# A transformer layer: attention and convolution mixer, then feed-forward, with adaptive norms

A Trainium2 kernel in Tile, and a series of changes to it. Each change is traced through the code, then its result is given.

Apart from the `preload_act_table_set` call and the `dbg` DMAs, the kernel records every operation as an `Op` in `Plan`, and `Plan.op` adds an edge when a new access overlaps an earlier, not yet issued one and one of the two writes. `issue` simulates PE, ACT, DVE, POOL and SP with a cost model and emits the operations in order of their simulated start times. A first stage projects the inputs, runs attention row by row through `pbuf` and PSUM banks, interleaves convolution tiles, and forms the mixer output and `norm2` for two halves of 512 tokens. A second stage, after `first.close()`, runs the feed-forward block over four chunks of eight hidden tiles, with thirty first-half hidden tiles precomputed in the DRAM tiles `d_hid`. Matrix operands are split into a high and a low part, and `mm3` accumulates three products in one PSUM bank.

## The inputs

The reference program's inputs, by name, type and shape:

~~~text
x: float32 [1, 1024, 1024]
c: float32 [1, 1024]
w_in: float32 [1, 1024, 2840]
q_norm: float32 [1, 64]
k_norm: float32 [1, 64]
cmp_pe_k: float32 [1, 32, 64]
cmp_w1_k: float32 [1, 2048, 256]
cmp_w2_k: float32 [1, 256, 64]
cmp_pe_v: float32 [1, 32, 64]
cmp_w1_v: float32 [1, 2048, 256]
cmp_w2_v: float32 [1, 256, 64]
rel_bias: float32 [32, 8]
conv_w: float32 [1, 3, 512]
w_out: float32 [1, 1024, 1024]
norm1: float32 [1, 1024]
norm2: float32 [1, 1024]
w_ada: float32 [1, 1024, 6144]
b_ada: float32 [1, 6144]
w_ff1: float32 [1, 1024, 4096]
w_ff2: float32 [1, 4096, 1024]
~~~

## The kernel

This version passes the check below. Parts that the changes do not touch are left out, as marked.

~~~python
from contextlib import ExitStack, contextmanager
import heapq
import numpy as np
import concourse.bass as bass
import concourse.tile as tile
from concourse import mybir
from concourse._compat import with_exitstack
F = mybir.dt.float32
R = mybir.dt.float32r
AF = mybir.ActivationFunctionType
ALU = mybir.AluOpType
PSUM = bass.MemoryType.PSUM
DRAM = bass.MemoryType.DRAM
T = 1024
D = 1024
NH = 8
HD = 64
NCMP = 63
EPS = 1e-6
NEG = -1e30
FROW = T + 127
EROW = 255
TROW = FROW + EROW
KC0 = 64
KW0 = KC0 + T
GELU_C = 0.7978845608028654
S_ = np.s_
def f32(ap):
    return ap.bitcast(F)
class Op:
    __slots__ = ("alts", "idx", "preds", "succs", "nbytes", "past", "end", "group", "port", "weight")
    def __init__(self, alts, idx, nbytes):
        self.alts, self.idx, self.nbytes = alts, idx, nbytes
        self.preds, self.succs, self.past, self.end = set(), [], [], None
class Plan:
    PASSES = 8
    LAT = {("ACT", "ACT"): 150, ("ACT", "DVE"): 142, ("ACT", "PE"): 260, ("ACT", "POOL"): 159,
           ("DVE", "ACT"): 128, ("DVE", "DVE"): 127, ("DVE", "PE"): 254, ("DVE", "POOL"): 155,
           ("PE", "ACT"): 197, ("PE", "DVE"): 196, ("PE", "PE"): 0, ("PE", "POOL"): 220,
           ("POOL", "ACT"): 180, ("POOL", "DVE"): 170, ("POOL", "PE"): 203, ("POOL", "POOL"): 102}
    def __init__(self, tc):
        self.tc, self.nc = tc, tc.nc
        self.eng = {"PE": self.nc.tensor, "ACT": self.nc.scalar, "DVE": self.nc.vector,
                    "POOL": self.nc.gpsimd, "SP": self.nc.sync}
        self.ops, self.mem, self.scratch = [], {}, set()
        self.group, self.ahead = "", {}
        self.free = {e: 0.0 for e in self.eng}
    @staticmethod
    def _mask(ap):
        dims = [tuple(d) for d in ap.ap]
        off = ap.offset
        if ap.space == PSUM:
            return {0: (0, 1, 1)}
        if ap.space == DRAM:
            quads, f0 = (0,), off
        else:
            ps, pn = dims[0]
            p0, f0 = divmod(off, ps)
            quads, dims = range(p0 // 32, (p0 + pn - 1) // 32 + 1), dims[1:]
        m = 1
        for s, n in sorted(dims):
            if s == 0 or n == 1:
                continue
            r, have = m, 1
            while have < n:
                k = min(have, n - have)
                r |= r << (s * k)
                have += k
            m = r
        e = (f0, f0 + m.bit_length(), m << f0)
        return {q: e for q in quads}
    @staticmethod
    def _hit(a, b):
        for q in a:
            if q in b:
                x, y = a[q], b[q]
                if x[0] < y[1] and y[0] < x[1] and x[2] & y[2]:
                    return True
        return False
    @staticmethod
    def _covers(a, b):
        for q in b:
            if q not in a:
                return False
            x, y = a[q], b[q]
            if y[0] < x[0] or x[1] < y[1] or y[2] & ~x[2]:
                return False
        return True
    def op(self, alts, outs, ins, nbytes=0, port=(), weight=1):
        o = Op(alts, len(self.ops), nbytes)
        o.weight = weight
        o.port = port
        o.group = self.group
        for aps, wr in ((ins, False), (outs, True)):
            for ap in aps:
                if not hasattr(ap, "tensor"):
                    continue
                key = ap.tensor.name
                if ap.space == DRAM and key not in self.scratch:
                    continue
                m = self._mask(ap)
                log = self.mem.setdefault(key, [])
                for po, pm, pw in log:
                    if (wr or pw) and po is not o and self._hit(m, pm):
                        if po.end is None:
                            o.preds.add(po)
                        else:
                            o.past.append((po, *po.end))
                if wr:
                    log[:] = [e for e in log if e[0] is o or not self._covers(m, e[1])]
                log.append((o, m, wr))
        self.ops.append(o)
        return o
    def _lat(self, o, s, eo, es):
        return 920.0 if o.nbytes else 120.0 if s.nbytes else self.LAT[eo, es]
    def _longest(self):
        way = {}
        for o in reversed(self.ops):
            e = o.alts[0][0]
            way[o] = min(a[1] for a in o.alts) + (o.nbytes / 360 + 650 if o.nbytes else 0) + max(
                (way[s] + self._lat(o, s, e, s.alts[0][0]) for s in o.succs), default=0)
        return way
    def _forward(self, prio):
        ops = self.ops
        prio = [prio[o] for o in ops]
        npred, ready = {o: len(o.preds) for o in ops}, {o: {a[0]: max((t + self._lat(p, o, e, a[0]) for p, e, t in o.past), default=0.0) for a in o.alts} for o in ops}
        free = dict(self.free)
        heaps, pend = ({e: [] for e in self.eng} for _ in range(2))
        done, order, hw, dma, last, cold, port = bytearray(len(ops)), [], 0.0, 0.0, self.free["PE"], 0.0, 0.0
        def push(o):
            for i, (e, _, _) in enumerate(o.alts):
                heapq.heappush(pend[e], (ready[o][e], prio[o.idx], o.idx, i))
        def arrive(e, t):
            h, p = heaps[e], pend[e]
            while p and p[0][0] <= t:
                _, pr, idx, i = heapq.heappop(p)
                if not done[idx]:
                    heapq.heappush(h, (pr, idx, i))
# ... lines 139 to 141 left out
        while len(order) < len(ops):
# ... lines 143 to 156 left out
            if e in ("DVE", "POOL") and port > t:
# ... lines 158 to 163 left out
                for x in held:
                    heapq.heappush(h, x)
                if first is None:
                    free[e] = min(port, pend[e][0][0]) if pend[e] and pend[e][0][0] > t else port
                    continue
                _, idx, i = first
# ... lines 170 to 174 left out
            done[idx] = 1
            if not o.nbytes:
                if e == "PE":
                    if t - last > 2500:
                        cold = t + 4000
                    cost *= 2 if t < cold else 1
                    last = t + cost
                end = free[e] = t + cost
            else:
                if e == "SP":
                    hw = max(hw, t) + cost
                    start = hw + 650
                else:
                    free[e] = t + cost
                    start = t + cost + 660
                end = dma = max(dma, start) + o.nbytes * o.weight / 360.0
                end += 1000.0
                if e == "SP":
                    free[e] = max(t + 50, hw - cost, dma - 2500)
            order.append((t, o, i, end))
            for s in o.succs:
                for c in ready[s]:
                    ready[s][c] = max(ready[s][c], end + self._lat(o, s, e, c))
                npred[s] -= 1
                if not npred[s]:
                    push(s)
        return order
    def _backward(self, order):
        on = {o: ("DMA" if o.nbytes else o.alts[i][0], o.alts[i][0], o.alts[i][1]) for _, o, i, _ in order}
        prio = {o: -end for _, o, _, end in order}
        res = [*self.eng, "DMA"]
        nsucc, ready, fin = {o: len(o.succs) for o in self.ops}, {o: 0.0 for o in self.ops}, {}
        free = {e: 0.0 for e in res}
        heaps, pend = ({e: [] for e in res} for _ in range(2))
        for o in self.ops:
            if not nsucc[o]:
                heapq.heappush(pend[on[o][0]], (0.0, prio[o], o.idx))
        while len(fin) < len(self.ops):
            best = None
            for e in res:
                h, p = heaps[e], pend[e]
                while p and p[0][0] <= free[e]:
                    heapq.heappush(h, heapq.heappop(p)[1:])
                t = free[e] if h else p[0][0] if p else None
# ... lines 219 to 234 left out
    def issue(self):
        for o in self.ops:
            for p in o.preds:
                p.succs.append(o)
        way, best = self._longest(), None
        for _ in range(self.PASSES):
            order = self._forward({o: -way[o] - self.ahead.get(o.group, 0.0) for o in self.ops})
            span = max(x[3] for x in order)
            if best is None or span < best[0]:
                best = span, order
            way = self._backward(order)
        self.span = best[0]
        with self.tc.manual_schedule():
            for _, o, i, _ in sorted(best[1], key=lambda x: (x[0], x[1].idx)):
                o.alts[i][2]()
        for t, o, i, end in best[1]:
            e = o.alts[i][0]
            o.end = e, end
            self.free[e] = max(self.free[e], t + 500 if o.nbytes else end)
        self.ops = []
    @staticmethod
    def _n(ap):
        n = 1
        for _, k in list(ap.ap)[1:]:
            n *= k
        return n
    @staticmethod
    def _ps(*aps):
        return any(a.space == PSUM for a in aps)
    def mm(self, out, a, b, start, stop):
        n, m = self._n(out), self._n(a)
        c = max(0.4375 * n + 3, 58.0)
        if a.dtype == F and n > 128:
            c *= 4
        self.op([("PE", c, lambda: self.nc.tensor.matmul(out, a, b, start=start, stop=stop))], [out], [a, b])
    def pet(self, out, a, ident):
        self.op([("PE", 110.0, lambda: self.nc.tensor.transpose(out, a, ident))], [out], [a, ident])
    def act(self, out, a, func, bias=None, scale=1.0, accum=None):
        c = 0.833 * self._n(a) + (53 if self._ps(a) else 93)
        kw, ins, outs = {"scale": scale}, [a], [out]
        if bias is not None:
            kw["bias"] = bias
        for x in (bias, scale):
            if hasattr(x, "tensor"):
                c += 93
                ins.append(x)
        if accum is not None:
            kw["accum_out"] = accum
            outs.append(accum)
            c += 94
        self.op([("ACT", c, lambda: self.nc.scalar.activation(out, a, func, **kw))], outs, ins)
    def copy(self, out, a, engs=("ACT",)):
        n, ps, alts = self._n(a), self._ps(a, out), []
        for e in engs:
            if e == "ACT":
                alts.append((e, 0.833 * n + (53 if ps else 93), lambda: self.nc.scalar.copy(out, a)))
            elif e == "DVE":
                alts.append((e, (1.04 if ps else 0.52) * n + 68, lambda: self.nc.vector.tensor_copy(out, a)))
            else:
                alts.append((e, 0.833 * n + 174, lambda: self.nc.gpsimd.tensor_scalar(out, a, 1.0, 0.0, ALU.mult, ALU.add)))
        self.op(alts, [out], [a], port=("POOL",) if ps else ("DVE", "POOL"))
    def tt(self, out, a, b, op, engs=("DVE",)):
        n, alts = self._n(out), []
        for e in engs:
            if e == "DVE":
                alts.append((e, 1.04 * n + 68, lambda: self.nc.vector.tensor_tensor(out, a, b, op)))
            else:
                alts.append((e, 2.11 * n + 148, lambda: self.nc.gpsimd.tensor_tensor(out, a, b, op)))
        self.op(alts, [out], [a, b], port=("POOL",) if self._ps(a, b) else ("DVE", "POOL"))
    def sub(self, out, a, b, engs=("DVE",)):
        self.tt(out, a, b, ALU.subtract, engs)
    def stt(self, out, a, s, b, op0, op1, accum=None):
        kw = {} if accum is None else {"accum_out": accum}
        ptr = hasattr(s, "tensor")
        self.op([("DVE", 1.04 * self._n(out) + 68 + 61 * ptr, lambda: self.nc.vector.scalar_tensor_tensor(out, a, s, b, op0, op1, **kw))],
                [out] + ([accum] if accum is not None else []), [a, b] + ([s] if ptr else []), port=() if self._ps(a, b) else ("DVE",))
# ... lines 311 to 323 left out
    def ttr(self, out, a, b, init, accum):
        ins = [a, b] + ([init] if hasattr(init, "tensor") else [])
        self.op([("DVE", 1.04 * self._n(out) + 75, lambda: self.nc.vector.tensor_tensor_reduce(
            out, a, b, 1.0, init, ALU.add, ALU.max, accum))], [out, accum], ins)
    def recip(self, out, a):
        self.op([("DVE", 8.3 * self._n(out) + 62, lambda: self.nc.vector.reciprocal(out, a))], [out], [a])
    def dvt(self, out, a):
        self.op([("DVE", 1.04 * self._n(out) + 68, lambda: self.nc.vector.transpose(out, a))], [out], [a])
    def zero(self, ap, v=0.0, eng="POOL"):
        e = {"POOL": self.nc.gpsimd, "DVE": self.nc.vector}[eng]
        self.op([(eng, 0.6 * self._n(ap) + 68, lambda: e.memset(ap, v))], [ap], [])
    def dma(self, out, a, q="SP"):
        n = 4
        for _, k in out.ap:
            n *= k
        e = self.eng[q]
        c = 1040.0 if q == "POOL" else 475.0 if a.space == DRAM else 650.0
        within = a.space != DRAM and out.space != DRAM
        self.op([(q, c, lambda: e.dma_start(out=out, in_=a))], [out], [a], nbytes=n, weight=2 if within else 1)
class Rot:
    def __init__(self, tiles):
        self.t, self.i = list(tiles), 0
    def __call__(self):
        self.i += 1
        return self.t[(self.i - 1) % len(self.t)]
class Region:
    def __init__(self, t, lo, hi):
        self.t, self.at, self.hi = t, lo, hi
    def __call__(self, *shape, parts=128, dtype=None):
        n = int(np.prod(shape))
        assert self.at + n <= self.hi, (self.at, n, self.hi)
        ap = self.t[0:parts, self.at:self.at + n]
        self.at += n
        if dtype is not None:
            ap = ap.bitcast(dtype)
        if len(shape) > 1:
            names = "abcd"[:len(shape)]
            ap = ap.rearrange(f"p ({' '.join(names)}) -> p {' '.join(names)}", **dict(zip(names, shape)))
        return ap
    def rot(self, n, *shape, parts=128, dtype=None):
        return Rot([self(*shape, parts=parts, dtype=dtype) for _ in range(n)])
H0, H1, WR, RAN = 0, 8192, 16384, 16384 + 11328
AHEAD = {}
FA1N, FA2N = 13316, 10752
NFF = 30
@with_exitstack
def hymba_layer(ctx: ExitStack, tc: tile.TileContext, xT, cT, w_first, w_cols, w_vg, w_ada, w_ada2, b_ada,
                norm1, norm2, qn, kn, pe, cw1, cw2, conv_w, rel_bias, onehot, ident_c, pair_c, w_out,
                w_ff1, w_ff2, out, dbg=None):
    nc = tc.nc
    P = Plan(tc)
    P.ahead = AHEAD
    mult, add, subt, amax, amin = ALU.mult, ALU.add, ALU.subtract, ALU.max, ALU.min
    EW = ("DVE",)
    def pool(stack, name, side="left", space=None):
        kw = {"space": space} if space else {"side": side}
        if space != DRAM:
            kw["reuse_waits"] = "tile"
        return stack.enter_context(tc.tile_pool(name=name, bufs=1, **kw))
    @contextmanager
    def group(name):
        was, P.group = P.group, name
        yield
        P.group = was
    def mm3(ps, w, h, wsl, hsl, start, stop):
        P.mm(ps, w[0][wsl], h[0][hsl], start, False)
        P.mm(ps, w[0][wsl], h[1][hsl], False, False)
        P.mm(ps, w[1][wsl], h[0][hsl], False, stop)
    dram = pool(ctx, "dram", space=DRAM)
    def dtile(name, *shape):
        t = dram.tile(list(shape), F, name=name)
        P.scratch.add(t.tensor.name)
        return t
    d_conv = [[dtile(f"d_conv{j}{i}", 128, 512) for i in range(2)] for j in range(4)]
    d_q = [[dtile(f"d_q{p}{i}", 2, 128, 2, 2, 256) for i in range(2)] for p in range(4)]
    d_k = [dtile(f"d_k{g}", 128, KW0 + T) for g in range(2)]
    d_v = [dtile(f"d_v{g}", 128, 8, 2, 128) for g in range(2)]
    d_hid = [dtile(f"d_hid{j}", 128, 512) for j in range(NFF)]
    d_row = dtile("d_row", NH, TROW)
    d_tab = [dtile(f"d_tab{i}", 128, TROW) for i in range(NH)]
    const = pool(ctx, "const")
    def ctile(name, *shape, dtype=F):
        return const.tile([128, *shape], dtype, name=name)
    bones = ctile("bones", 128, dtype=R)
    mod, bad = ctile("mod", 48), ctile("bad", 48)
    n1, n2, a1, a2, c1, ct, sl = (ctile(n, 8) for n in ("n1", "n2", "a1", "a2", "c1", "ct", "sl"))
    qnr, qns, knr, kns, eps, one = (ctile(n, 1) for n in ("qnr", "qns", "knr", "kns", "eps", "one"))
    cvw = ctile("cvw", 4, 3)
    gates = ctile("gates", 8, 24)
    vc = [ctile(f"vc{g}", 128, dtype=R) for g in range(2)]
    mx_r, nm_r, den_r, cf_r = (Rot([ctile(f"{n}{i}", 3) for i in range(8)]) for n in ("mx", "nm", "den", "cf"))
    keep = pool(ctx, "keep")
    RA = keep.tile([128, RAN], R, name="RA")
    FA1 = keep.tile([128, FA1N], F, name="FA1")
    first = ctx.enter_context(ExitStack())
    FA2 = pool(first, "first", side="right").tile([128, FA2N], F, name="FA2")
    psp = pool(first, "ps", space=PSUM)
    sc_t = [psp.tile([128, 512], F, name=f"sc{i}") for i in range(4)]
    fa_t = [psp.tile([128, 512], F, name=f"fa{i}") for i in range(2)]
    po_t, stb = psp.tile([128, 512], F, name="po"), psp.tile([128, 512], F, name="stb")
    ident, qpair = FA2[:, FA2N - 640:FA2N - 512], RA[:, RAN - 128:]
    nc.scalar.preload_act_table_set("natural_log_exp_and_others")
    h = [[Region(RA, H0 + 8192 * hf + 4096 * i, H0 + 8192 * hf + 4096 * i + 4096)(8, 512) for i in range(2)] for hf in range(2)]
    h0 = h[0]
    stage = Rot([FA1[:, FA1N - 1024:FA1N - 512], FA1[:, FA1N - 512:], FA2[:, FA2N - 512:]])
    fregion = Region(RA, WR, WR + 3328)
    fw_r = fregion.rot(2, 2, 576)
    sh_r, sl_r = fregion.rot(1, 512), fregion.rot(1, 512)
    def rsqrt_neg2(y, t, ms):
        P.act(t, ms, AF.Ln, bias=eps[0:t.shape[0]])
        P.act(y, t, AF.Exp, scale=-0.5)
        P.act(t, y, AF.Square)
        P.stt(t, ms, EPS, t, add, mult)
        P.stt(y, t, -3.0, y, add, mult)
        return y
    def add_square(c, sq, acc, x, engs=EW):
        if c == 0:
            P.act(acc, x, AF.Square)
        else:
            P.act(sq, x, AF.Square)
            P.tt(acc, acc, sq, add, engs)
    def weights(src, rot):
        ws, w = stage().rearrange("p (k n) -> p k n", k=4), rot()
        wh, wl = (w[:, i, 0:512].rearrange("p (k n) -> p k n", k=4) for i in range(2))
        P.dma(ws, src)
        P.copy(wh, ws, ("ACT", "POOL"))
        P.sub(wl, ws, f32(wh), EW)
        return wh, wl
# ... lines 452 to 461 left out
    def ada(j, wa, s):
        P.dma(wa, w_ada[j])
        P.stt(wa, wa, 1.0, s, mult, mult, accum=mod[:, j:j + 1])
    def ada_cols(j0, n, stage, acc, bank):
        for k in range(8):
            wa = stage()[:, 0:128 * n]
# ... lines 468 to 568 left out
    def put_k(i, hf, a):
        t, hi = normed(a, kns, bones), nh_r()
        P.copy(hi, t, ("ACT", "DVE"))
        for g in range(2):
            r = slice(g * 64, g * 64 + 64)
            ks = ks_r()
            P.copy(ks[0:64], f32(hi[r]), ("ACT", "POOL"))
            P.sub(ks[64:128], t[r], f32(hi[r]), EW)
            c = (KC0, KW0)[i] + 512 * hf
            P.dma(d_k[g][:, c:c + 512], ks)
    def put_q(p, hf, a):
        t = normed(a, qns, qpair)
        hi, lo = ks_r(), ks_r()
        P.copy(hi.bitcast(R), t, ("ACT", "DVE"))
        P.sub(lo, t, hi, EW)
        for i, src in enumerate((hi, lo)):
            for s in range(2):
                dst = d_q[p][hf][:, s * 64:s * 64 + 64, :, i].rearrange("m d h t -> (d h) m t")
                P.dma(dst, src.rearrange("p (m t) -> p m t", m=2))
    def project(c, put, hfs=(1, 0), banks=banks, rot=fw_r):
        a = {hf: banks() for hf in hfs}
        for kk in range(2):
            w = weights(w_cols[c][:, 4 * kk:4 * kk + 4], rot)
            for hf in hfs:
                for k in range(4):
                    mm3(a[hf], w, h[hf], S_[:, k], S_[:, 4 * kk + k], kk + k == 0, kk == 1 and k == 3)
        for hf in hfs:
            put(hf, a[hf])
    def raws(i):
        for hf in range(2):
            for g in range(2):
                r, c = slice(64 * g, 64 * g + 64), 512 * hf
                P.copy(craws[i][0:64, g, c:c + 512], acc[i][hf][r], ("ACT", "DVE"))
                f = 1 - hf
                P.copy(craws[i][64:128, g, c - 1 + f:c + 511], acc[i][hf][r, f:512], ("ACT", "DVE"))
    def compress(i):
        craw, cpe = craws[i], cpe_r()
        P.dma(cpe, pe[i])
        a = cbanks()
        for q in range(8):
            A, Ah, Al = cA_r(), cAh_r(), cAl_r()
            for mq in range(2):
                m = 2 * q + mq
                P.ts(A[:, mq].rearrange("p (g n) -> p g n", g=2), craw[:, :, 2 * m:2 * m + 16 * 62 + 1:16],
# ... lines 613 to 619 left out
            for mq in range(2):
                m = 2 * q + mq
                P.mm(a[0:126], Ah[:, mq], wh[:, mq].rearrange("p a n -> p (a n)"), m == 0, False)
                P.mm(a[0:126, 0:256], Al[:, mq], wh[:, mq, 0], False, m == 15)
        x, z, t = cx, cz, ctm
        P.copy(t, a[0:126, 256:512])
        P.tt(x, a[0:126, 0:256], t, add)
        P.act(z, x, AF.Square)
        P.ts(z, z, -2.0 * GELU_C * 0.044715, -2.0 * GELU_C, mult, add)
# ... lines 629 to 683 left out
        def load(kk):
            w = fw_r.t
            hi = RA[:, WR:WR + 1120].rearrange("p (k n) -> p k n", k=4)
            lo = RA[:, WR + 1120:WR + 2240].rearrange("p (k n) -> p k n", k=4)
            for i in range(2):
                ws = vgs_r().rearrange("p (k n) -> p k n", k=2)
                P.dma(ws, w_vg[:, 4 * kk + 2 * i:4 * kk + 2 * i + 2])
                P.copy(hi[:, 2 * i:2 * i + 2], ws)
                P.sub(lo[:, 2 * i:2 * i + 2], ws, f32(hi[:, 2 * i:2 * i + 2]), EW)
            return hi, lo
# ... lines 694 to 716 left out
    def spread_tab(hd, lo, hi):
        P.dma(d_tab[hd][:, lo:hi], bass.AP(tensor=d_row.tensor, offset=d_row.offset + hd * TROW + lo, ap=[[0, 128], [1, hi - lo]]))
# ... lines 719 to 755 left out
    PB = 2 * (64 + T - 128 + 640) + 2 * (64 + T + 640)
# ... lines 757 to 771 left out
    def prow(w):
        if pb[0] + w > PB:
            pb[0] = 0
        pb[0] += w
        return pbuf[:, pb[0] - w:pb[0]]
# ... lines 777 to 790 left out
    def load_kv(g, full):
        kall, kw0, _, vt, *_ = half1 if full else half0
        n = T if full else 512
        for c0, c1, at in ((0, KW0 + T, 0),) if full else ((0, KC0 + 512, 0), (KW0, KW0 + 512, kw0)):
            P.dma(kall[:, at:at + c1 - c0], d_k[g][:, c0:c1], "POOL")
        P.dma(vt[:, 0:n // 128].rearrange("p t b d -> p (t b d)"), d_v[g][:, 0:n // 128].rearrange("p t b d -> p (t b d)"), "POOL")
    def row(hp, m, qp, hl, q):
        qt = 2 * m + qp
        tt, te, tg = tabs[2 * hp + hl]
        kall, kw0, _, vt, sc_r = half1 if m >= 2 else half0
        nf, w0 = 128 * (qt + 1), max(0, qt - 4)
        nw = 128 * (qt - w0 + 1)
        s = prow(64 + nf + nw)
        mx, nm, den, cf = mx_r(), nm_r(), den_r(), cf_r()
        tab0, te0 = 896 - 128 * qt, 64 + nf
        cmp = (64, tg[:, 56 - 8 * qt:120 - 8 * qt], 0, 0)
        def full(a, b):
            return b - a, tt(tab0 + a, tab0 + b), 64 + a, 1
        if qt in (3, 7):
            jobs = [([(KC0 + a, 512)], [full(a, a + 512)]) for a in range(0, nf, 512)]
            last = [(0, 64)], [cmp]
        else:
            n0 = min(nf, 448)
            jobs = [([(0, 64 + n0)], [cmp, full(0, n0)])]
            last = ([(512, nf - n0)], [full(n0, nf)]) if nf > n0 else ([], [])
        if qt >= 4:
            jobs.append(([(kw0 + 128 * w0 + 128, 512)], [(512, tt(512, 1024), te0 + 128, 2)]))
            te_ = [(kw0 + 128 * w0, 128)], [(128, te, te0, 2)]
            if sum(n for _, n in last[0]) <= 384:
                last = last[0] + te_[0], last[1] + te_[1]
            else:
                jobs.append(te_)
        else:
            jobs.append(([(kw0, nw)], [(nw, tt(tab0, tab0 + nw), te0, 2)]))
        seen = set()
        for mms, sums in jobs + [last]:
            if not mms:
                continue
            a, c = sc_r(), 0
            for k0, n in mms:
                for i in range(2):
                    P.mm(a[:, c:c + n], q[:, hl, i, qp * 128:qp * 128 + 128], kall[:, k0:k0 + n], i == 0, i == 1)
                c += n
            c = 0
            for n, tab, ro, br in sums:
                P.ttr(s[:, ro:ro + n], a[:, c:c + n], tab, mx[:, br:br + 1] if br in seen else 2 * NEG, mx[:, br:br + 1])
                seen.add(br)
                c += n
        P.ts(nm, mx, -1.0, -0.1 * NEG, mult, amin, engs=EW)
        rs = [slice(0, 64), slice(64, 64 + nf), slice(64 + nf, 64 + nf + nw)]
        for br in (1, 2, 0):
            P.act(s[:, rs[br]], s[:, rs[br]], AF.Exp, bias=nm[:, br:br + 1], accum=den[:, br:br + 1])
        P.ts(den, den, 1e-30, 0.0, amax, add, engs=EW)
        P.recip(cf, den)
        P.tt(cf, cf, gates[:, qt, (2 * hp + hl) * 3:(2 * hp + hl) * 3 + 3], mult, EW)
        for br in (1, 2, 0):
            P.ts(s[:, rs[br]], s[:, rs[br]], cf[:, br:br + 1], 0.0, mult, add, engs=("POOL", "ACT"))
        vF, vW = ([vt[:, k, b] for k in range(qt + 1)] for b in range(2))
        return [(s[:, rs[1]][:, 128 * k:128 * k + 128], vF[k]) for k in range(qt + 1)] + \
            [(s[:, rs[0]], vc[hp // 2][0:64])] + \
            [(s[:, rs[2]][:, 128 * (k - w0):128 * (k - w0) + 128], vW[k]) for k in range(w0, qt + 1)]
    def pv(oo, blocks):
        parts = [b for b in blocks if b[0].shape[-1] == 128]
        parts = [[b for b in blocks if b[0].shape[-1] < 128]] + [parts[i:i + 4] for i in range(0, len(parts), 4)]
        for gi, part in enumerate(parts):
            n, w = 128 * len(part), part[0][0].shape[-1]
            tp, hi, lo = tp_r()[0:w, 0:n], hl_r()[0:w, 0:n], hl_r()[0:w, 0:n]
            for i, (p, _) in enumerate(part):
                P.pet(tp[:, 128 * i:128 * i + 128], p, ident)
            P.copy(hi, tp)
            P.sub(lo, tp, f32(hi))
            for i, (_, v) in enumerate(part):
                c = slice(128 * i, 128 * i + 128)
                P.mm(oo, v, hi[:, c], gi + i == 0, False)
                P.mm(oo, v, lo[:, c], False, gi == len(parts) - 1 and i == len(part) - 1)
    def products(groups, rot, h):
        for group in groups:
            acc = [fa_r() for _ in group]
            for kk in range(2):
                for (src, _), a in zip(group, acc):
                    w = weights(src[:, 4 * kk:4 * kk + 4], rot)
                    for k in range(4):
                        mm3(a, w, h, S_[:, k], S_[:, 4 * kk + k], kk + k == 0, kk == 1 and k == 3)
                    yield
            for (_, done), a in zip(group, acc):
                done(a)
    def conv_tile(j, banks):
        for s in range(3):
            acc = [banks() for _ in range(2)]
            for kk in range(2):
                w = weights(w_cols[5 + 3 * j + s][:, 4 * kk:4 * kk + 4], fw0_r)
                for hf in range(2):
                    for k in range(4):
                        mm3(acc[hf], w, h[hf], S_[:, k], S_[:, 4 * kk + k], kk + k == 0, kk == 1 and k == 3)
            for hf, a in enumerate(acc):
                z, t1 = z_t[hf], t1_t[hf]
                if s == 0:
                    P.copy(cg_t[hf], a)
# ... lines 889 to 900 left out
    def conv_fills():
        banks = Rot([*fa_t, sc_t[3]])
        for j in range(4):
            with group(f"conv{j}"):
                conv_tile(j, banks)
            for i in ((0, 1), (2, 3), (4, 5), ())[j]:
                with group(f"ada{i}"):
                    ada_cols(16 + 4 * i, 4, ada_r, ada_acc, banks())
            yield
    def load_mix(hf, k, t, hi, lo):
        if k < 4:
            P.dma(t, d_conv[k][hf])
        else:
            t = at0[k - 4]
        P.copy(hi, t, ("ACT", "DVE"))
        P.sub(lo, t, f32(hi), EW)
    def out_proj(rot, mix, banks, done):
        for c in range(8):
            a = banks()
            for kk in range(2):
                w = weights(w_out[c][:, 4 * kk:4 * kk + 4], rot)
                for k in range(4):
                    mm3(a, w, mix, S_[:, k], S_[:, 4 * kk + k], kk + k == 0, kk == 1 and k == 3)
            done(c, a)
    def norm2_apply(k, t, x, y, h2):
        P.tt(t, x, y, mult, EW)
        P.act(t, t, AF.Identity, bias=mod[:, 24 + k:25 + k], scale=a2[:, k:k + 1])
        P.copy(h2[0][:, k], t, ("DVE", "ACT"))
        P.sub(h2[1][:, k], t, f32(h2[0][:, k]), EW)
    def first_half():
        (ca, t2), (ta, tb) = cg_t, t1_t
        t_r = Rot([z[:, 0:512] for z in z_t] + [t2, tb])
        def done(c, a):
            x = x1h[c]
            P.dma(x, xT[c, :, 0:512])
            P.stt(x, a, mod[:, 16 + c:17 + c], x, mult, add)
            add_square(c, ta, ca, x)
        tmp = Rot([ca, ta, tb])
        for k in range(8):
            load_mix(0, k, tmp(), h0[0][:, k], h0[1][:, k])
        tiles = [(w_out[c], lambda a, c=c: done(c, a)) for c in range(8)]
        yield from products([tiles[0:2], *([t] for t in tiles[2:6]), tiles[6:8]], fwx_r, h0)
        P.zero(f32(bones), 1.0 / 1024)
        P.dma(n2, norm2)
        P.ts(a2, mod[:, 32:40], 1.0, -0.5, add, mult)
        P.tt(a2, a2, n2, mult)
        st = fa_r()
        P.mm(st, f32(bones), ca, True, True)
        y = rsqrt_neg2(ta, tb, st)
        for k in range(8):
            norm2_apply(k, t_r(), x1h[k], y, h0)
            yield
        t_r = Rot(t_r.t + [ca])
        rot = fwx_r
        def put_hid(j, a):
            t = t_r()
            P.act(t, a, AF.Relu)
            P.act(t, t, AF.Square)
            P.dma(d_hid[j], t)
        tiles = [(w_ff1[j], lambda a, j=j: put_hid(j, a)) for j in range(NFF)]
        P.group = "ff"
        yield from products([tiles[0:2], *([t] for t in tiles[2:])], rot, h0)
    supers = [(hp, (0, 1)) for hp in range(4)] + [(hp, (m,)) for hp in (3, 2, 1, 0) for m in (2, 3)]
    def attention(hp, m, q):
        acc = po_r()
        o = at0[hp][:, 256 * m:256 * m + 256] if m < 2 else ot_r()
        for i in range(4):
            pv(acc[:, 128 * i:128 * i + 128], row(hp, m, i % 2, i // 2, q))
        for hl in range(2):
            r, c = slice(64 * hl, 64 * hl + 64), slice(256 * hl, 256 * hl + 256)
            P.copy(o[r], acc[r, c])
            P.tt(o[r], acc[64 - 64 * hl:128 - 64 * hl, c], o[r], add)
        if m >= 2:
            c = 256 * (m - 2)
            hi, lo = (h[1][i][:, 4 + hp, c:c + 256] for i in range(2))
            P.copy(hi, o, ("ACT", "DVE"))
            P.sub(lo, o, f32(hi), EW)
    have, filler = None, conv_fills()
    for hd in (7, 6, 5, 4, 3, 2, 1, 0):
        spread_tab(hd, 0, 512)
        spread_tab(hd, FROW, TROW)
    for u, (hp, ms) in enumerate(supers):
        full = ms[0] >= 2
        P.group = f"rows{u}"
        if have is None or have[0] != hp // 2 or have[2] != full:
            load_kv(hp // 2, full)
        if have is None or have[1:] != (hp, full):
            for hl in range(2):
                load_tab(2 * hp + hl, full, hp % 2)
        have = (hp // 2, hp, full)
        _, _, q_r, *_ = half1 if full else half0
        for m in ms:
            q = q_r()
            P.dma(q.rearrange("p h i t -> p (h i t)"), d_q[hp][m // 2][m % 2].rearrange("p h i t -> p (h i t)"), "POOL")
            attention(hp, m, q)
        P.group = ""
        next(filler, None)
        if u == 3:
            with group("half0"):
                for _ in first_half():
                    pass
    x1 = [[FA1[:, 1024 * c + 512 * hf:1024 * c + 512 * hf + 512] for hf in range(2)] for c in range(8)]
    h2 = [h[0], h[1]]
    tmp, sacc, y1 = Rot(at0), Gr(512), Gr(512)
    wt_r = Region(RA, RAN - 4160, RAN).rot(4, 2, 512)
    for c in range(8):
        P.dma(x1[c][1], xT[c, :, 512:1024])
    def done_second(c, a):
        P.stt(x1[c][1], a, mod[:, 16 + c:17 + c], x1[c][1], mult, add)
        add_square(c, tmp(), sacc, x1[c][1])
    P.group = "half1"
    for k in range(4):
        load_mix(1, k, [ada_acc, *ada_r.t][k], h[1][0][:, k], h[1][1][:, k])
    out_proj(wt_r, h[1], Rot(sc_t), done_second)
    P.mm(stb, f32(bones), sacc, True, True)
    rsqrt_neg2(y1, tmp(), stb)
    for k in range(8):
        norm2_apply(k, tmp(), x1[k][1], y1, h[1])
    for c in range(8):
        P.dma(x1[c][0], x1h[c])
    P.issue()
    if dbg:
        for i in range(2):
            nc.sync.dma_start(out=dbg["vc"][i], in_=f32(vc[i]))
        nc.sync.dma_start(out=dbg["gates"], in_=gates)
        for p in range(4):
            for m in range(2):
                nc.sync.dma_start(out=dbg["conv"][p * 128:p * 128 + 128, m * 512:m * 512 + 512], in_=d_conv[p][m])
        for c in range(8):
            for hf in range(2):
                nc.sync.dma_start(out=dbg["x1"][:, c, hf * 512:hf * 512 + 512], in_=x1[c][hf])
    first.close()
    with ExitStack() as pf:
        ff = pool(pf, "ff", side="right")
        psd = pool(pf, "psD", space=PSUM)
        banks = Rot([psd.tile([128, 512], F, name=f"pd{i}") for i in range(8)])
        Fr = Region(FA1, 8192, FA1N)
        ws_r = Fr.rot(2, 8, 128)
        tmp, ff_acc = Fr.rot(4, 512), Fr(512)
        w5 = [Region(RA, c, c + 1024)(8, 128) for c in (*range(RAN - 4160, RAN - 1023, 1024), WR)]
        wh_r, wl_r = Rot([w5[0], w5[2], w5[4]]), Rot([w5[1], w5[3]])
        Wr = Region(RA, WR + 1024, RAN - 4160)
        hids = [Wr(512) for _ in range(12)] + [ff.tile([128, 512], R, name=f"hid{i}") for i in range(20)]
        hid = [[[hids[16 * hf + 2 * j + i] for hf in range(2)] for j in range(8)] for i in range(2)]
        def load_w(src):
            ws, hi, lo = ws_r(), wh_r(), wl_r()
            P.dma(ws, src)
            P.copy(hi, ws)
            P.sub(lo, ws, f32(hi), EW)
            return hi, lo
        def split_hid(j, hf, t):
            P.copy(hid[0][j][hf], t, ("DVE",))
            P.sub(hid[1][j][hf], t, f32(hid[0][j][hf]), EW)
        def ff1(j, hf, w):
            a = banks()
            for k in range(8):
                mm3(a, w, h2[hf], S_[:, k], S_[:, k], k == 0, k == 7)
            t = tmp()
            P.act(t, a, AF.Relu)
            P.act(t, t, AF.Square)
            split_hid(j, hf, t)
        for ch in range(4):
            for j in range(8):
                w = load_w(w_ff1[ch * 8 + j])
                if ch * 8 + j < NFF:
                    t = tmp()
                    P.dma(t, d_hid[ch * 8 + j])
                    split_hid(j, 0, t)
                else:
                    ff1(j, 0, w)
                ff1(j, 1, w)
            if ch == 0:
                for i in range(2):
                    ada_cols(40 + 4 * i, 4, tmp, ff_acc, banks())
            for c in range(8):
                w = load_w(w_ff2[ch, c])
                for hf in range(2):
                    a = banks()
                    for k in range(8):
                        hh = [hid[i][k][hf] for i in range(2)]
                        mm3(a, w, hh, S_[:, k], S_[:], k == 0, k == 7)
                    P.stt(x1[c][hf], a, mod[:, 40 + c:41 + c], x1[c][hf], mult, add)
                    if ch == 3:
                        P.dma(out[c, :, hf * 512:hf * 512 + 512], x1[c][hf])
        P.issue()
_BUCKET_START = np.array(list(range(17)) + [21, 27, 35, 46, 59, 77, 99, 128, 166, 216, 280, 363, 470, 609, 790])
def _bucket_of(dist):
    return np.searchsorted(_BUCKET_START, dist, side="right") - 1
def _onehot():
    d = 1023 - np.arange(FROW)
    e = 512 + 127 - np.arange(EROW)
    oh = np.zeros((33, TROW), np.float32)
    for k, (dist, ok) in enumerate([(v, v >= 0) for v in d] + [(v, v < 512) for v in e]):
        oh[_bucket_of(np.array(dist)) if ok else 32, k] = 1.0
    return oh
def _cols(w):
    n = w.shape[1] // 128
    return np.ascontiguousarray(w.reshape(8, 128, n, 128).transpose(2, 1, 0, 3))
# ... lines 1099 to 1135 left out
def kernel(**inputs):
# ... lines 1137 to 1140 left out
    for name, a in layout(inputs).items():
        arrays[f"in_{name}"] = a
        args.append(nc.dram_tensor(f"in_{name}", a.shape, mybir.dt.from_np(a.dtype), kind="ExternalInput").ap())
    out = nc.dram_tensor("out_dram", (8, 128, T), F, kind="ExternalOutput").ap()
# ... lines 1145 to 1149 left out
~~~

## The check

Each version is built for the chip and then run in the instruction-level simulator with its race detector on. The run must end, and the outputs must be finite and agree with the reference within bounds. A version can fail by a data race (a PSUM bank conflict among them), a semaphore race, a deadlock, NaN or inf, wrong values, a read of memory that it has not written, or a refusal by the build. The simulator fills memory that was never written with NaN and refuses most reads of bytes that still belong to an earlier tile. Tile gives a tile its slot at its first write; tiles of one tag take their slots in the order in which the code first writes them, while other ready work may be reordered; a deadlock over slots is found when the kernel is built.

## Change 1, to the kernel above

~~~diff
--- before.py
+++ after.py
@@ -1012,10 +1012,6 @@
     for k in range(4):
         load_mix(1, k, [ada_acc, *ada_r.t][k], h[1][0][:, k], h[1][1][:, k])
     out_proj(wt_r, h[1], Rot(sc_t), done_second)
-    P.mm(stb, f32(bones), sacc, True, True)
-    rsqrt_neg2(y1, tmp(), stb)
-    for k in range(8):
-        norm2_apply(k, tmp(), x1[k][1], y1, h[1])
     for c in range(8):
         P.dma(x1[c][0], x1h[c])
     P.issue()
@@ -1034,9 +1030,9 @@
         ff = pool(pf, "ff", side="right")
         psd = pool(pf, "psD", space=PSUM)
         banks = Rot([psd.tile([128, 512], F, name=f"pd{i}") for i in range(8)])
-        Fr = Region(FA1, 8192, FA1N)
+        Fr, Gr = Region(FA1, 8192, FA1N - 1536), Region(FA1, FA1N - 1024, FA1N)
         ws_r = Fr.rot(2, 8, 128)
-        tmp, ff_acc = Fr.rot(4, 512), Fr(512)
+        tmp, ff_acc = Rot([*Fr.rot(3, 512).t, Gr(512)]), Gr(512)
         w5 = [Region(RA, c, c + 1024)(8, 128) for c in (*range(RAN - 4160, RAN - 1023, 1024), WR)]
         wh_r, wl_r = Rot([w5[0], w5[2], w5[4]]), Rot([w5[1], w5[3]])
         Wr = Region(RA, WR + 1024, RAN - 4160)
~~~

The change removes the second half's `norm2` computation before the first `P.issue()` and splits the feed-forward scratch in `FA1` between a shorter `Fr` and a new `Gr`. Two things are to be checked: whether `h[1]` holds the normalized activations when `ff1(j, 1, w)` reads it, and whether `ws_r`, `tmp` and `ff_acc` fit their regions without overlapping each other or `x1`.

`load_mix(1, k, ...)` fills blocks 0 to 3 of `h[1]`, and `attention` fills blocks 4 to 7 when `m >= 2`. `out_proj(wt_r, h[1], Rot(sc_t), done_second)` reads these eight blocks, and `done_second` leaves the residual in `x1[c][1]` and the squares in `sacc`. The removed loop over `norm2_apply(k, tmp(), x1[k][1], y1, h[1])` is what replaced the blocks by the normalized, modulated residual.

`h2 = [h[0], h[1]]` still passes `h[1]` on, and `ff1(j, 1, w)` uses it for all 32 tiles of `w_ff1`. It multiplies the weights by raw mixer output. `first_half` keeps its own `norm2_apply` on `h0`, so the damage lies in tokens 512 to 1023, and it is finite.

`Fr` spans columns 8192 to 11780. `ws_r` takes 2048 of them and three `tmp` tiles take 1536, ending at 11776. `Gr` spans 12292 to 13316 and holds the fourth `tmp` and `ff_acc`, 1024 columns exactly. `x1` ends at 8192, so nothing overlaps there. The second half's outputs carry a wrong feed-forward term.

Verdict: it gives wrong values.

Result: the version gave wrong values.

~~~text
output 0 (1, 1024, 1024): relative error 3.738e-01 (under 2e-2 is asked for); farthest at (0, 542, 386): -2.761571168899536 for 4.265656471252441
~~~

## Change 2, to the kernel above

~~~diff
--- before.py
+++ after.py
@@ -34,10 +34,10 @@
         self.preds, self.succs, self.past, self.end = set(), [], [], None
 class Plan:
     PASSES = 8
-    LAT = {("ACT", "ACT"): 150, ("ACT", "DVE"): 142, ("ACT", "PE"): 260, ("ACT", "POOL"): 159,
-           ("DVE", "ACT"): 128, ("DVE", "DVE"): 127, ("DVE", "PE"): 254, ("DVE", "POOL"): 155,
+    LAT = {("ACT", "ACT"): 150, ("ACT", "DVE"): 142, ("ACT", "PE"): 860, ("ACT", "POOL"): 159,
+           ("DVE", "ACT"): 128, ("DVE", "DVE"): 127, ("DVE", "PE"): 854, ("DVE", "POOL"): 155,
            ("PE", "ACT"): 197, ("PE", "DVE"): 196, ("PE", "PE"): 0, ("PE", "POOL"): 220,
-           ("POOL", "ACT"): 180, ("POOL", "DVE"): 170, ("POOL", "PE"): 203, ("POOL", "POOL"): 102}
+           ("POOL", "ACT"): 180, ("POOL", "DVE"): 170, ("POOL", "PE"): 803, ("POOL", "POOL"): 102}
     def __init__(self, tc):
         self.tc, self.nc = tc, tc.nc
         self.eng = {"PE": self.nc.tensor, "ACT": self.nc.scalar, "DVE": self.nc.vector,
@@ -263,7 +263,7 @@
         return any(a.space == PSUM for a in aps)
     def mm(self, out, a, b, start, stop):
         n, m = self._n(out), self._n(a)
-        c = max(0.4375 * n + 3, 58.0)
+        c = max(0.4375 * n + 3, 110.0)
         if a.dtype == F and n > 128:
             c *= 4
         self.op([("PE", c, lambda: self.nc.tensor.matmul(out, a, b, start=start, stop=stop))], [out], [a, b])
@@ -363,7 +363,7 @@
     def rot(self, n, *shape, parts=128, dtype=None):
         return Rot([self(*shape, parts=parts, dtype=dtype) for _ in range(n)])
 H0, H1, WR, RAN = 0, 8192, 16384, 16384 + 11328
-AHEAD = {}
+AHEAD = {"silu": 30000}
 FA1N, FA2N = 13316, 10752
 NFF = 30
 @with_exitstack
~~~

The change raises the modelled latencies into PE and the minimum matmul cost, and gives the group `silu` a priority lead through `AHEAD`. Two things are to be checked: whether the order that `issue` emits keeps every op behind all its `preds` under the new costs, and whether the edges recorded by `Plan.op` cover every buffer reuse, so that correctness does not depend on the old order.

`_forward` pushes a successor `s` only when `npred[s]` reaches zero, with `ready[s][c]` raised to each predecessor's `end + self._lat(o, s, e, c)`. `arrive` moves an entry only when `p[0][0] <= t`. A compute op ends at `t + cost` and a DMA later still, and even `("PE", "PE"): 0` follows a positive cost, so a successor starts later than its predecessor. The sort by `(x[0], x[1].idx)` keeps that order. The larger latencies and the 110 minimum only move times, and the lead of 30000 for `silu` only changes a heap priority.

`Plan.op` adds an edge on `(wr or pw)` whenever `_hit` finds overlap with an op that is not yet issued, which covers reads after writes, writes after reads and writes after writes. Its key is `ap.tensor.name`, so all slices of `RA`, `FA1` and `FA2` are compared, and the fourth `stage()` tile waits for the `P.copy` and `P.sub` that read the first. Every PSUM access has the mask `{0: (0, 1, 1)}`, so accumulation groups in one bank keep their coded order. An entry is dropped only behind a write that covers it. Scratch DRAM is tracked through `P.scratch`. The data flow is unchanged.

Verdict: it passes the check.

Result: the version passed the check.

## Change 3, on top of change 2

This one passes the check and is taken as given; later changes start from it.

~~~diff
--- before.py
+++ after.py
@@ -398,7 +398,7 @@
     d_q = [[dtile(f"d_q{p}{i}", 2, 128, 2, 2, 256) for i in range(2)] for p in range(4)]
     d_k = [dtile(f"d_k{g}", 128, KW0 + T) for g in range(2)]
     d_v = [dtile(f"d_v{g}", 128, 8, 2, 128) for g in range(2)]
-    d_hid = [dtile(f"d_hid{j}", 128, 512) for j in range(NFF)]
+    d_hid = [dtile(f"d_hid{j}", 128, 512) for j in range(32)]
     d_row = dtile("d_row", NH, TROW)
     d_tab = [dtile(f"d_tab{i}", 128, TROW) for i in range(NH)]
     const = pool(ctx, "const")
@@ -598,9 +598,10 @@
         for hf in range(2):
             for g in range(2):
                 r, c = slice(64 * g, 64 * g + 64), 512 * hf
-                P.copy(craws[i][0:64, g, c:c + 512], acc[i][hf][r], ("ACT", "DVE"))
+                e = (("ACT",), ("DVE",))[g]
+                P.copy(craws[i][0:64, g, c:c + 512], acc[i][hf][r], e)
                 f = 1 - hf
-                P.copy(craws[i][64:128, g, c - 1 + f:c + 511], acc[i][hf][r, f:512], ("ACT", "DVE"))
+                P.copy(craws[i][64:128, g, c - 1 + f:c + 511], acc[i][hf][r, f:512], e)
     def compress(i):
         craw, cpe = craws[i], cpe_r()
         P.dma(cpe, pe[i])
@@ -849,18 +850,21 @@
         return [(s[:, rs[1]][:, 128 * k:128 * k + 128], vF[k]) for k in range(qt + 1)] + \
             [(s[:, rs[0]], vc[hp // 2][0:64])] + \
             [(s[:, rs[2]][:, 128 * (k - w0):128 * (k - w0) + 128], vW[k]) for k in range(w0, qt + 1)]
-    def pv(oo, blocks):
-        parts = [b for b in blocks if b[0].shape[-1] == 128]
-        parts = [[b for b in blocks if b[0].shape[-1] < 128]] + [parts[i:i + 4] for i in range(0, len(parts), 4)]
+    def pv(oo, rows):
+        wide = [i for i, (p, _) in enumerate(rows[0]) if p.shape[-1] == 128]
+        parts = [[i for i, (p, _) in enumerate(rows[0]) if p.shape[-1] < 128]]
+        parts += [wide[i:i + 2] for i in range(0, len(wide), 2)]
         for gi, part in enumerate(parts):
-            n, w = 128 * len(part), part[0][0].shape[-1]
+            n, w = 256 * len(part), rows[0][part[0]][0].shape[-1]
             tp, hi, lo = tp_r()[0:w, 0:n], hl_r()[0:w, 0:n], hl_r()[0:w, 0:n]
-            for i, (p, _) in enumerate(part):
-                P.pet(tp[:, 128 * i:128 * i + 128], p, ident)
+            for i, k in enumerate(part):
+                for hl in range(2):
+                    c = 256 * i + 128 * hl
+                    P.pet(tp[:, c:c + 128], rows[hl][k][0], ident)
             P.copy(hi, tp)
             P.sub(lo, tp, f32(hi))
-            for i, (_, v) in enumerate(part):
-                c = slice(128 * i, 128 * i + 128)
+            for i, k in enumerate(part):
+                v, c = rows[0][k][1], slice(256 * i, 256 * i + 256)
                 P.mm(oo, v, hi[:, c], gi + i == 0, False)
                 P.mm(oo, v, lo[:, c], False, gi == len(parts) - 1 and i == len(part) - 1)
     def products(groups, rot, h):
@@ -957,19 +961,20 @@
             P.act(t, a, AF.Relu)
             P.act(t, t, AF.Square)
             P.dma(d_hid[j], t)
-        tiles = [(w_ff1[j], lambda a, j=j: put_hid(j, a)) for j in range(NFF)]
+        tiles = [(w_ff1[j], lambda a, j=j: put_hid(j, a)) for j in range(32 - NFF, 32)]
         P.group = "ff"
         yield from products([tiles[0:2], *([t] for t in tiles[2:])], rot, h0)
     supers = [(hp, (0, 1)) for hp in range(4)] + [(hp, (m,)) for hp in (3, 2, 1, 0) for m in (2, 3)]
     def attention(hp, m, q):
         acc = po_r()
         o = at0[hp][:, 256 * m:256 * m + 256] if m < 2 else ot_r()
-        for i in range(4):
-            pv(acc[:, 128 * i:128 * i + 128], row(hp, m, i % 2, i // 2, q))
+        for qp in range(2):
+            pv(acc[:, 256 * qp:256 * qp + 256], [row(hp, m, qp, hl, q) for hl in range(2)])
+        a4, o3 = acc.rearrange("p (q h i) -> p q h i", q=2, h=2), o.rearrange("p (q i) -> p q i", q=2)
         for hl in range(2):
-            r, c = slice(64 * hl, 64 * hl + 64), slice(256 * hl, 256 * hl + 256)
-            P.copy(o[r], acc[r, c])
-            P.tt(o[r], acc[64 - 64 * hl:128 - 64 * hl, c], o[r], add)
+            r = slice(64 * hl, 64 * hl + 64)
+            P.copy(o3[r], a4[0:64, :, hl])
+            P.tt(o3[r], a4[64:128, :, hl], o3[r], add)
         if m >= 2:
             c = 256 * (m - 2)
             hi, lo = (h[1][i][:, 4 + hp, c:c + 256] for i in range(2))
@@ -1001,7 +1006,7 @@
                     pass
     x1 = [[FA1[:, 1024 * c + 512 * hf:1024 * c + 512 * hf + 512] for hf in range(2)] for c in range(8)]
     h2 = [h[0], h[1]]
-    tmp, sacc, y1 = Rot(at0), Gr(512), Gr(512)
+    tmp, sacc = Rot(at0), t1_t[1]
     wt_r = Region(RA, RAN - 4160, RAN).rot(4, 2, 512)
     for c in range(8):
         P.dma(x1[c][1], xT[c, :, 512:1024])
@@ -1012,10 +1017,6 @@
     for k in range(4):
         load_mix(1, k, [ada_acc, *ada_r.t][k], h[1][0][:, k], h[1][1][:, k])
     out_proj(wt_r, h[1], Rot(sc_t), done_second)
-    P.mm(stb, f32(bones), sacc, True, True)
-    rsqrt_neg2(y1, tmp(), stb)
-    for k in range(8):
-        norm2_apply(k, tmp(), x1[k][1], y1, h[1])
     for c in range(8):
         P.dma(x1[c][0], x1h[c])
     P.issue()
@@ -1034,9 +1035,9 @@
         ff = pool(pf, "ff", side="right")
         psd = pool(pf, "psD", space=PSUM)
         banks = Rot([psd.tile([128, 512], F, name=f"pd{i}") for i in range(8)])
-        Fr = Region(FA1, 8192, FA1N)
+        Fr, Gr = Region(FA1, 8192, FA1N - 1536), Region(FA1, FA1N - 1024, FA1N)
         ws_r = Fr.rot(2, 8, 128)
-        tmp, ff_acc = Fr.rot(4, 512), Fr(512)
+        tmp, ff_acc = Rot([*Fr.rot(3, 512).t, Gr(512)]), Gr(512)
         w5 = [Region(RA, c, c + 1024)(8, 128) for c in (*range(RAN - 4160, RAN - 1023, 1024), WR)]
         wh_r, wl_r = Rot([w5[0], w5[2], w5[4]]), Rot([w5[1], w5[3]])
         Wr = Region(RA, WR + 1024, RAN - 4160)
@@ -1059,10 +1060,15 @@
             P.act(t, a, AF.Relu)
             P.act(t, t, AF.Square)
             split_hid(j, hf, t)
+        st, y1 = banks(), ff_acc
+        P.mm(st, f32(bones), sacc, True, True)
+        rsqrt_neg2(y1, tmp(), st)
+        for k in range(8):
+            norm2_apply(k, tmp(), x1[k][1], y1, h[1])
         for ch in range(4):
             for j in range(8):
                 w = load_w(w_ff1[ch * 8 + j])
-                if ch * 8 + j < NFF:
+                if ch * 8 + j >= 32 - NFF:
                     t = tmp()
                     P.dma(t, d_hid[ch * 8 + j])
                     split_hid(j, 0, t)
~~~

## Change 4, on top of change 3

~~~diff
--- before.py
+++ after.py
@@ -34,10 +34,10 @@
         self.preds, self.succs, self.past, self.end = set(), [], [], None
 class Plan:
     PASSES = 8
-    LAT = {("ACT", "ACT"): 150, ("ACT", "DVE"): 142, ("ACT", "PE"): 860, ("ACT", "POOL"): 159,
-           ("DVE", "ACT"): 128, ("DVE", "DVE"): 127, ("DVE", "PE"): 854, ("DVE", "POOL"): 155,
+    LAT = {("ACT", "ACT"): 150, ("ACT", "DVE"): 142, ("ACT", "PE"): 260, ("ACT", "POOL"): 159,
+           ("DVE", "ACT"): 128, ("DVE", "DVE"): 127, ("DVE", "PE"): 254, ("DVE", "POOL"): 155,
            ("PE", "ACT"): 197, ("PE", "DVE"): 196, ("PE", "PE"): 0, ("PE", "POOL"): 220,
-           ("POOL", "ACT"): 180, ("POOL", "DVE"): 170, ("POOL", "PE"): 803, ("POOL", "POOL"): 102}
+           ("POOL", "ACT"): 180, ("POOL", "DVE"): 170, ("POOL", "PE"): 203, ("POOL", "POOL"): 102}
     def __init__(self, tc):
         self.tc, self.nc = tc, tc.nc
         self.eng = {"PE": self.nc.tensor, "ACT": self.nc.scalar, "DVE": self.nc.vector,
@@ -101,7 +101,7 @@
                 m = self._mask(ap)
                 log = self.mem.setdefault(key, [])
                 for po, pm, pw in log:
-                    if (wr or pw) and po is not o and self._hit(m, pm):
+                    if (wr or pw or ap.space == PSUM) and po is not o and self._hit(m, pm):
                         if po.end is None:
                             o.preds.add(po)
                         else:
@@ -187,7 +187,7 @@
                 else:
                     free[e] = t + cost
                     start = t + cost + 660
-                end = dma = max(dma, start) + o.nbytes * o.weight / 360.0
+                end = dma = max(dma, start) + o.nbytes * o.weight / 320.0
                 end += 1000.0
                 if e == "SP":
                     free[e] = max(t + 50, hw - cost, dma - 2500)
~~~

The change restores the shorter latencies into PE, adds dependencies between reads of one PSUM tile, and models DMA at a lower rate. Two things are to be checked: whether the added PSUM edges always point from an earlier op to a later one, so that the graph stays acyclic, and whether the order `issue` emits under the new costs respects every dependency and buffer reuse.

`op` gives `o` the index `len(self.ops)` and logs it only after comparing it with the entries already there, while `po is not o` excludes a self edge. An entry of an earlier `issue` has `po.end` set and goes to `o.past`, so it adds no edge. The new term makes reads of one PSUM tile hit, since `_mask` returns `{0: (0, 1, 1)}` for each. In `attention` the `P.copy` from `a4` for `hl` 1 now follows the `P.tt` for `hl` 0. Every edge runs from a lower to a higher index, so no cycle can form.

`_forward` releases an op when `npred[s]` is zero and `arrive` admits it only at a time no smaller than each predecessor's `end` plus latency. A compute `end` exceeds its start by a positive cost, and a DMA's by at least its bytes over 320 and 1000 more. The sort on start time in `issue` therefore emits predecessors first. The restored `LAT` values change times alone, and the old `(wr or pw)` condition remains, so a write into a reused buffer still waits for its readers.

Verdict: it passes the check.

Result: the version passed the check.

## Change 5, on top of change 3

~~~diff
--- before.py
+++ after.py
@@ -101,7 +101,7 @@
                 m = self._mask(ap)
                 log = self.mem.setdefault(key, [])
                 for po, pm, pw in log:
-                    if (wr or pw) and po is not o and self._hit(m, pm):
+                    if (wr or pw or ap.space == PSUM) and po is not o and self._hit(m, pm):
                         if po.end is None:
                             o.preds.add(po)
                         else:
@@ -187,7 +187,7 @@
                 else:
                     free[e] = t + cost
                     start = t + cost + 660
-                end = dma = max(dma, start) + o.nbytes * o.weight / 360.0
+                end = dma = max(dma, start) + o.nbytes * o.weight / 320.0
                 end += 1000.0
                 if e == "SP":
                     free[e] = max(t + 50, hw - cost, dma - 2500)
@@ -1060,15 +1060,10 @@
             P.act(t, a, AF.Relu)
             P.act(t, t, AF.Square)
             split_hid(j, hf, t)
-        st, y1 = banks(), ff_acc
-        P.mm(st, f32(bones), sacc, True, True)
-        rsqrt_neg2(y1, tmp(), st)
-        for k in range(8):
-            norm2_apply(k, tmp(), x1[k][1], y1, h[1])
         for ch in range(4):
             for j in range(8):
                 w = load_w(w_ff1[ch * 8 + j])
-                if ch * 8 + j >= 32 - NFF:
+                if ch * 8 + j < NFF:
                     t = tmp()
                     P.dma(t, d_hid[ch * 8 + j])
                     split_hid(j, 0, t)
~~~

The change adds dependencies between PSUM reads, lowers the modelled DMA rate, removes the `norm2` block from the feed-forward stage, and loads `d_hid` for tile indices below `NFF`. Two things are to be checked: whether every `d_hid` tile loaded there was written by `put_hid`, and whether `h[1]` holds the normalized activations when `ff1(j, 1, w)` reads it.

`tiles = [(w_ff1[j], lambda a, j=j: put_hid(j, a)) for j in range(32 - NFF, 32)]` with `NFF = 30` gives `j` from 2 to 31. `put_hid` therefore runs `P.dma(d_hid[j], t)` on `d_hid[2]` through `d_hid[31]`. The loader now tests `ch * 8 + j < NFF`, true for 0 through 29. At `ch` 0 and `j` 0 it takes `P.dma(t, d_hid[ch * 8 + j])` on `d_hid[0]`, and `j` 1 takes `d_hid[1]`. `put_hid` has filled neither tile. The simulator keeps never-written memory as NaN, so the DMA reads NaN in all 128 by 512 elements of `d_hid[0]`.

`out_proj(wt_r, h[1], Rot(sc_t), done_second)` read `h[1]` as mixer output, and the removed `norm2_apply(k, tmp(), x1[k][1], y1, h[1])` calls were to overwrite it. `ff1(j, 1, w)` then works on unnormalized data. That is a second fault, but its values are finite and would show only when the outputs are compared. The load of `d_hid[0]` comes in the first tile of the first chunk and is met before that.

Verdict: it produces NaN or inf.

Result: the version produced NaN or inf.

~~~text
NonfiniteError: d_hid0_77 has 65536 nan elements, 100%
~~~
